# A change to a kernel

A Trainium2 kernel in raw Bass. Each change is traced through the code before it is run; then its result is given, and at the end why.

## The inputs

From the reference program:

~~~python
D_MODEL = 1024
BATCH = 1
SEQ = 512
DEPTH = 2
CTX_LEN = 256
GRID_W = 64
N_MOD = 6
RMS_EPS = 1e-6
NEG_INF = -1e30
D_POOL = D_MODEL // 2
POOL_WINDOWS = (2, 4, 8, 16)
D_POOL_GROUP = D_POOL // len(POOL_WINDOWS)
NA_HEAD_DIM = 64
D_NA = D_MODEL - D_POOL
NA_HEADS = D_NA // NA_HEAD_DIM
WIN_R = 8
WIN_C = 16
D_IN_EVEN = D_POOL + 3 * D_NA
RW_HEAD = 64
RW_HEADS = D_MODEL // RW_HEAD
DECAY_LORA = 64
AAA_LORA = 64
GATE_LORA = 128
GN_EPS = 64e-5
D_FF = 4 * D_MODEL
MEM_LEN = 256
HEAD_DIM = 64
N_CONV_GROUPS = 6
CONV_CH = N_CONV_GROUPS * HEAD_DIM
CONV_WIDTH = 31
N_Q_HEADS = 6
N_KV_HEADS = 2
SWA_Q = N_Q_HEADS * HEAD_DIM
SWA_KV = N_KV_HEADS * HEAD_DIM
WINDOW = 128
BLOCK = 128
N_MEM_HEADS = 4
MEM_W = N_MEM_HEADS * HEAD_DIM
D_MIX = CONV_CH + SWA_Q + MEM_W
D_IN = 2 * CONV_CH + SWA_Q + 2 * SWA_KV + MEM_W
D_FF_2 = 2816
ROPE_THETA = 10000.0
EPS = 1e-6
_drawn_inputs = setup_inputs
def setup_inputs(seed=0):
    out = dict(first_inputs(seed))
    for name, value in second_inputs(seed + 1).items():
        if name != "x":
            out[name + "_2"] = value
    return out
def setup_inputs(seed=0):
    import zlib
    import numpy as np
    out = dict(_drawn_inputs(seed))
    spreads = {}
    factors = {'ev_rpb': 8.0,
     'rw_w1': 8.0,
     'rw_w2': 8.0,
     'rw_a0': 3.79,
     'rw_a1': 4.809,
     'rw_a2': 4.802,
     'rw_kk': 3.08,
     'rw_lnb': 8.0,
     'ffn1_norm_2': 4.893,
     'mix_norm_2': 4.823,
     'conv_b_2': 2.883,
     'conv_ln_g_2': 4.988,
     'conv_ln_b_2': 5.543,
     'swa_q_norm_2': 8.0,
     'swa_k_norm_2': 8.0,
     'swa_sinks_2': 50.472,
     'mem_norm_2': 8.0,
     'mem_q_norm_2': 8.0,
     'mem_k_norm_2': 8.0,
     'ffn2_norm_2': 5.398}
    for name, (base, spread) in spreads.items():
        noise = np.random.default_rng([zlib.crc32(name.encode()), seed]).standard_normal(out[name].shape)
        drawn = base * np.exp(spread * noise) if base else spread * noise
        out[name] = jnp.asarray(drawn.astype(out[name].dtype))
    for name, factor in factors.items():
        out[name] = (out[name] * factor).astype(out[name].dtype)
    return out
~~~

## The kernel

This version passes the check below. Parts that the changes do not touch are left out, as marked.

~~~python
from collections import defaultdict
from contextlib import ExitStack
import numpy as np
import concourse.bass as bass
from concourse import mybir
P = 128
D = 1024
KD = D // P
LAT = 512
CTX = 256
TOK = LAT + CTX
FF1 = 4096
# ... lines 13 to 15 left out
C = 64
CHUNKS = TOK // C
CTX_CHUNKS = CTX // C
PAIRS = KD
# ... lines 20 to 25 left out
LEVELS = 6
# ... lines 27 to 167 left out
    half = C // 2
# ... lines 169 to 200 left out
def build_program(nc, panels, vecs, consts, x_in, c_in, mem_in, pool_w, bias, pos, window_in, out, x_save):
    npanels = panels.shape[0]
    with ExitStack() as ctx:
        def sb(name, shape, dt=F32):
            return ctx.enter_context(nc.sbuf_tensor(name, shape, dt))
        sems = {}
        def sem(name):
            if name not in sems:
                sems[name] = ctx.enter_context(nc.semaphore(name))
            return sems[name]
# ... lines 211 to 215 left out
        rstd = sb("rstd", [P, TOK])
# ... lines 217 to 222 left out
        ps = ctx.enter_context(nc.psum_tensor("ps", [P, 8, 512], F32))
# ... lines 224 to 232 left out
        X, H, Y = (area(o, KD, TOK) for o in (X0, H0, Y0))
# ... lines 234 to 259 left out
        def ccol(name, c=0, n=1):
            return const[:, CONST_AT[name] + c:CONST_AT[name] + c + n]
        ident = ccol("ident", 0, P)
        head_ones = ccol("head_ones", 0, P)
        rotate = ccol("rotate", 0, P)
        SEG2 = ((0, 384), (384, TOK))
# ... lines 266 to 272 left out
        def even_units():
            units = []
            for h in range(8):
                base, ch = C * (h % 2), h // 2
                for qt in range(TOK // P):
                    lat = qt < LAT // P
                    lo = 0 if lat else LAT
                    units.append(dict(
                        q=qT[base:base + C, ch, qt * P:(qt + 1) * P],
                        keys=[kT[base:base + C, ch, a:b] for a, b in ([(0, LAT)] if lat else []) + [(LAT, TOK)]],
                        bias=bias_sb[:, h % 2, (7 - 2 * qt) * 64:(7 - 2 * qt) * 64 + LAT] if lat else None,
                        bias_head=h, width=TOK - lo, sink=None,
                        values=[vN[:, t, h * C:(h + 1) * C] for t in range(lo // P, TOK // P)],
                        base=base, dest=Y[base:base + C, 4 + ch, qt * P:(qt + 1) * P]))
            return units
        def conformer_units(l):
            units = []
            for i in range(6):
                base, ch = C * (i % 2), i // 2
                for qb in range(LAT // P):
                    lo = max(0, qb - 1)
                    n = (qb + 1 - lo) * P
                    units.append(dict(
                        q=q2[base:base + C, ch, qb * P:(qb + 1) * P],
                        keys=[q2[base:base + C, 3, lo * P:(qb + 1) * P]],
                        bias=window[:, 2 * P - n:2 * P], bias_head=None, width=n,
                        sink=vcol(f"sinks{l}", Q_ORDER[i]),
                        values=[v2[:, t, (i % 2) * C:(i % 2 + 1) * C] for t in range(lo, qb + 1)],
                        base=base, dest=Y[base:base + C, 3 + ch, qb * P:(qb + 1) * P]))
            for h in range(4):
                base, ch = C * (h % 2), h // 2
                for qb in range(LAT // P):
                    units.append(dict(
                        q=q2[base:base + C, 4 + ch, qb * P:(qb + 1) * P],
                        keys=[mk2[base:base + C, ch, :]], bias=None, bias_head=None, width=CTX, sink=None,
                        values=[mv2[:, t, h * C:(h + 1) * C] for t in range(2)],
# ... lines 309 to 316 left out
        V = area(X0, CHUNKS, PAIRS, C)
# ... lines 318 to 328 left out
        chunk_decay = sb("chunk_decay", [P, 2, CHUNKS])
        WORK = ((Y0, 2 * UNIT), (RING0, 3 * PANEL))
        BLOCK = CHUNKS * C
        SET = 8 * BLOCK + 2 * LAT
        sets = []
        for o, _ in WORK:
            sets.append(dict(
                kr=area(o, CHUNKS, 2, C), bkn=area(o + 2 * BLOCK, CHUNKS, 2 * C),
                uv=area(o + 4 * BLOCK, CHUNKS, 2, C),
                bv=area(o + 6 * BLOCK, CHUNKS, C), xt=area(o + 7 * BLOCK, CHUNKS, C),
                gram=area(o + 8 * BLOCK, LAT // C, 2, C)))
        bk = area(Y0 + SET, CHUNKS, 2, C)
        couple = area(RING0 + SET, 2, CHUNKS, C)
        spare = [area(o + SET + 2 * BLOCK + k * TOK, TOK) for o, _ in WORK for k in range(4)]
        f_kk, f_a, f_inc, f_inv, f_kd = spare[0:5]
        chunked = lambda f: f.rearrange("p (c t) -> p c t", t=C)
        f_x, f_am, f_y1 = (chunked(f) for f in spare[5:8])
        v_turned = area(RING0 + SET + 2 * BLOCK + 4 * TOK, LAT)
        assert all(SET + 2 * BLOCK + 4 * TOK + LAT <= n for _, n in WORK)
        f_cs = square[:, 1, :]
        HALF = CHUNKS // 2
        E_HALF = float(np.exp(-0.5))
        JOBS = 2 * PAIRS
# ... lines 352 to 359 stand in the diff
            return ctx_first + lat if d == 0 else ctx_first[::-1] + lat[::-1]
        def two_banks(b, n=TOK):
# ... lines 362 to 374 stand in the diff
            e["load"]()
            e["mod"](0, 0, 4)
            e["gains"](0, 0)
            e["norm_mod"](0, 0)
# ... lines 379 to 381 left out
            e["project"](2, SEG2, Y, Z, "attn")
            e["post"](Z, 0, 1)
            e["norm_mod"](0, 2)
            e["mlp"](SEG2, True)
# ... lines 386 to 416 left out
            def more(name, k=1):
                n[name] += k
                return n[name]
            def one(name):
                n[name] += 1
                return 1
            return n, more, one
        @block.sync
        def _(sp):
# ... lines 426 to 491 left out
            model(dict(load=load, mod=mod, gains=skip, norm_mod=skip, even_in=even_in, attention=skip, project=project,
                       post=skip, mlp=mlp, odd_in=odd_in, features=skip, prepare=skip, state_in=skip, solve=skip, state_out=skip,
                       readout=skip, odd_out=odd_out, tables=skip, norm_vec=skip, swiglu=swiglu, half_step=skip,
                       mix_in=mix_in, conv=skip, store=store))
            assert len(ends) == npanels
        @block.gpsimd
        def _(pool):
# ... lines 499 to 502 left out
            def attention(units, l):
                heads = []
                for u, unit in enumerate(units):
                    h = unit["bias_head"]
                    if h is not None and h not in heads:
# ... lines 508 to 514 left out
                        pool.dma_start(bias_sb[:, h % 2, :], bias[h]).then_inc(sem(f"bias{h % 2}"), 16)
# ... lines 516 to 518 left out
                n["tile"] += hi - lo
            def odd_in():
                if 2 * KD > 0:
                    pool.wait_ge(sem("x_chunk"), 2 * KD)
# ... lines 523 to 535 stand in the diff
                    pool.wait_ge(sem("decayed"), more("decayed"))
# ... lines 537 to 552 stand in the diff
                pool.dma_start(X[:, :, 0:LAT], x_save).then_inc(sem("x_back"), 16)
                pool.dma_start(X[:, :, LAT:TOK], mem_in).then_inc(sem("mem_in"), 16)
            def tables():
                if 4 * KD > 0:
# ... lines 557 to 560 left out
            model(dict(load=load, mod=mod, gains=skip, norm_mod=skip, even_in=even_in, attention=attention, project=skip,
                       post=skip, mlp=skip, odd_in=odd_in, features=skip, prepare=prepare, state_in=skip, solve=skip, state_out=skip,
# ... lines 563 to 565 left out
        def _(pe):
# ... lines 567 to 577 left out
            def accumulate(dest, left, right, nk=KD, ready=None):
                for k in range(nk):
                    if ready:
                        pe.wait_ge(sem(ready), more(ready))
                    ins = pe.matmul(dest, left(k), right(k), start=(k == 0), stop=(k == nk - 1))
# ... lines 583 to 594 left out
            def sums(lhs, count, lo, hi, src="square"):
# ... lines 596 to 598 left out
                for c in range(count):
                    if src == "square":
                        pe.wait_ge(sem("square"), more("square"))
                    for a, b, bank in norm_banks(lo, hi):
                        right = square[:, n["sq"] % 2, a - lo:b - lo] if src == "square" else conv_y[:, c, :]
# ... lines 604 to 610 left out
            def mod(i, lo, hi):
                for _ in range(lo, hi):
                    w = panel()
                    bank = tile()
# ... lines 615 to 716 left out
            def odd_in():
                n["h_act"] += KD
                w = panel()
                columns(w, [0], K, SEG2, ready="mix")
                columns(w, [1], MIX, SEG2, ready="mix")
                columns(w, [2], K, SEG1, ready="mix")
                ready = "mix"
                for _ in range(2):
                    columns(panel(), range(4), MIX, SEG2, ready=ready)
                    ready = None
                ready = "mix"
                for h in range(2):
                    w = panel()
                    lo = C if h == 0 else 0
                    for c in range(CHUNKS):
# ... lines 732 to 744 left out
            def half(h):
                return slice(C * h, C * h + C)
            def features(j, i):
                p, d = divmod(j, 2)
# ... lines 749 to 757 stand in the diff
                        elif what == "decay":
# ... lines 759 to 778 stand in the diff
                        for h in range(2):
                            right = S["kr"][half(h), c, :, :] if c < LAT // C else S["kr"][half(h), c, 0:1, :]
                            wd = 2 * C if c < LAT // C else C
                            o = n_c * 2 * C
                            pe.matmul(ps[:, bank + h, o:o + wd], bk[half(h), c, :, :].rearrange("p a b -> p (a b)"),
# ... lines 784 to 820 stand in the diff
                        ins = pe.matmul(ps[half(h), bank, k * C:(k + 1) * C], left(b * HALF + k, h), right(b * HALF + k, h),
                                        start=True, stop=True)
                return ins
            def state_in(j, s):
                d = j % 2
                S, c = sets[d], chunk_order(d)[s]
                if s == 0:
                    pe.wait_ge(sem("inverse"), 2 * LEVELS * (j + 1))
                pe.wait_ge(sem("state"), more("state"))
                for h in range(2):
                    ins = pe.matmul(ps[half(h), 6, 0:C], S["kr"][half(h), c, 0, :], state[half(h), d, :],
                                    start=True, stop=True)
                ins.then_inc(sem("from_state"), one("from_state"))
            def solve(j, s):
                d = j % 2
                S, c = sets[d], chunk_order(d)[s]
                pe.wait_ge(sem("residual"), more("residual"))
                for h in range(2):
                    ins = pe.matmul(ps[half(h), 6, C:2 * C], S["xt"][half(h), c, :], w0_neg[half(h), d, :],
                                    start=True, stop=True)
                ins.then_inc(sem("solved"), one("solved"))
                if c < LAT // C:
                    if n["y"] > 0:
                        pe.wait_ge(sem("y_read"), n["y"])
                    for h in range(2):
                        pe.matmul(ps[half(h), 7, 0:C], state[half(h), d, :], S["kr"][half(h), c, 1, :],
                                  start=True, stop=False)
            def state_out(j, s):
                d = j % 2
                S, c = sets[d], chunk_order(d)[s]
                pe.wait_ge(sem("update"), more("update"))
                if s < CHUNKS - 1:
                    for h in range(2):
                        ins = pe.matmul(ps[half(h), 6, 2 * C:3 * C], S["bkn"][:, c, half(h)], S["uv"][:, c, h, :],
# ... lines 855 to 895 left out
            model(dict(load=load, mod=mod, gains=skip, norm_mod=norm_mod, even_in=even_in, attention=attention,
                       project=project, post=post, mlp=mlp, odd_in=odd_in, features=features, prepare=prepare, state_in=state_in,
                       solve=solve, state_out=state_out, readout=readout, odd_out=skip, tables=skip,
                       norm_vec=norm_vec, swiglu=swiglu, half_step=skip, mix_in=mix_in, conv=conv, store=skip))
        @block.scalar
        def _(act):
            n, more, one = counting()
            sigmoid_used = [0, 0]
            def load():
                act.wait_ge(sem("small_in"), 48)
                act.activation(silu_c[:, :, :], raw_c[:, :, :], ACT.Sigmoid).then_inc(sem("sigmoid_c"), one("sigmoid_c"))
                n["source"] = "load"
            def squares(src, count, lo, hi, ready):
# ... lines 909 to 917 left out
                act.activation(rstd[:, 0:hi - lo], rstd[:, 0:hi - lo], ACT.Sqrt).then_inc(sem("std"), one("std"))
# ... lines 919 to 930 left out
            def norm_mod(i, which):
# ... lines 932 to 937 left out
                for c in range(KD):
                    act.wait_ge(sem("scaled"), more("scaled"))
                    for v, (a, b) in enumerate(((0, LAT), (LAT, TOK))):
                        if b <= hi:
                            ins = act.activation(H[:, c, a:b], H[:, c, a:b], ACT.Identity,
                                                 bias=mod_col(i, 3 * (which // 2), v, c), scale=gain[:, i, which, v, c:c + 1])
# ... lines 944 to 958 left out
            def attention(units, l):
                base = n["unit"]
                for i in range(len(units) + 2):
                    if i < len(units):
# ... lines 963 to 965 left out
                        act.activation(probs[:, u % 3, 0:w], probs[:, u % 3, 0:w], ACT.Exp,
                                           bias=stat[:, 4 * (u % 3) + 1:4 * (u % 3) + 2],
                                           accum_out=stat[:, 4 * (u % 3) + 2:4 * (u % 3) + 3]).then_inc(sem("exped"), one("exped"))
                        if unit["sink"] is not None:
                            act.activation(stat[:, 4 * (u % 3) + 3:4 * (u % 3) + 4], unit["sink"], ACT.Exp,
                                               bias=stat[:, 4 * (u % 3) + 1:4 * (u % 3) + 2]).then_inc(sem("exped_sink"), one("exped_sink"))
                    if i >= 2:
# ... lines 973 to 977 left out
                        act.copy(probsT[:, u % 2, 0:w], turned_ps(w)).then_inc(sem("turned_copy"), one("turned_copy"))
# ... lines 979 to 1002 left out
            def swiglu():
                for kind, g in mlp_steps(len(FF2_GROUPS)):
# ... lines 1005 to 1007 left out
                    for c in range(FF2_GROUPS[g]):
# ... lines 1009 to 1013 left out
                        act.activation(sig[:, n["sig"] % 2, :], ps[:, n["tile"] % 4, :], ACT.Sigmoid).then_inc(sem("sigmoid"), one("sigmoid"))
# ... lines 1015 to 1019 left out
            def odd_in():
                base = n["tile"]
                n["tile"] += 5 + 16 + 2 * CHUNKS + 8
# ... lines 1023 to 1027 left out
                act.copy(a_in, square[:, 1, :]).then_inc(sem("lora"), one("lora"))
                act.activation(gate_in, rstd[:, 0:LAT], ACT.Sigmoid).then_inc(sem("lora"), one("lora"))
                if 3 > 0:
                    act.wait_ge(sem("lora"), 3)
            def half(h):
                return slice(C * h, C * h + C)
            def features(j, i):
                p, d = divmod(j, 2)
                for at_slot, what in FEATURE_SLOTS:
                    if at_slot != i or (what == "norm" and d == 1):
                        continue
                    if what == "norm":
                        act.wait_ge(sem("feature_dve"), more("feature_dve"))
# ... lines 1041 to 1050 stand in the diff
                        dest, bias = f_cs, vcol(f"w0{d}", p)
# ... lines 1052 to 1089 stand in the diff
                act.wait_ge(sem("solved"), more("solved"))
                for h in range(2):
                    ins = act.copy(S["uv"][half(h), c, h, :], ps[half(h), 6, C:2 * C])
                ins.then_inc(sem("update"), one("update"))
            def readout(p):
                act.wait_ge(sem("read_pe"), more("read_pe", 2))
                act.copy(v_turned, ps[:, 2, :]).then_inc(sem("read_act_v"), one("read_act_v"))
# ... lines 1097 to 1100 left out
                act.activation(rstd[:, 0:LAT], rstd[:, 0:LAT], ACT.Sqrt).then_inc(sem("read_act_root"), one("read_act_root"))
# ... lines 1102 to 1105 left out
            def mix_in(l):
                n["tile"] += 4
                base = n["tile"]
                for m in (1, 3, 5):
# ... lines 1110 to 1114 left out
                    act.activation(sig[:, n["sig"] % 2, :], ps[:, (base + m) % 4, :], ACT.Sigmoid).then_inc(sem("sigmoid"), one("sigmoid"))
# ... lines 1116 to 1120 left out
            def conv(l):
# ... lines 1122 to 1125 left out
                for c in range(3):
                    act.wait_ge(sem("conv_z"), more("conv_z"))
                    act.activation(sig[:, c % 2, :] if c < 2 else rstd[:, 0:LAT], conv_y[:, c, :], ACT.Sigmoid).then_inc(sem("conv_sigmoid"), one("conv_sigmoid"))
            skip = lambda *a: None
            model(dict(load=load, mod=mod, gains=skip, norm_mod=norm_mod, even_in=even_in, attention=attention,
                       project=project, post=post, mlp=mlp, odd_in=odd_in, features=features, prepare=prepare, state_in=skip, solve=solve,
                       state_out=skip, readout=readout, odd_out=skip, tables=tables, norm_vec=norm_vec, swiglu=swiglu,
                       half_step=half_step, mix_in=mix_in, conv=conv, store=skip))
        @block.vector
        def _(dve):
            n, more, one = counting()
            def settle(ins):
                ins.then_inc(sem("own"), one("own"))
                dve.wait_ge(sem("own"), n["own"])
# ... lines 1140 to 1148 left out
            def mod(i, lo, hi):
                for j in range(lo, hi):
                    bank = tile()
# ... lines 1152 to 1180 left out
            def norm_vec(lo, hi, name, l, src):
                r = inverse_root(KD, lo, hi, 1.0 / D, 1e-6)
                dest, signal = (X, "x_chunk") if name == "final_norm" else (H, "h_dve")
# ... lines 1184 to 1187 left out
            def copies(dest, ms, segs):
                for m in ms:
                    for a, b in segs:
                        dve.tensor_copy(dest[:, m, a:b], tile()[:, 0:b - a]).then_inc(sem("tile_free"), one("tile_free"))
# ... lines 1192 to 1239 left out
            def attention(units, l):
                base = n["unit"]
                scale = C ** -0.5
                for i in range(len(units) + 4):
                    if i < len(units):
# ... lines 1245 to 1251 left out
                        if unit["bias"] is not None:
                            wb = min(w, LAT)
                            if unit["bias_head"] is not None:
                                h = unit["bias_head"]
                                dve.wait_ge(sem(f"bias{h % 2}"), 16 * (h // 2 + 1))
                            ins = dve.scalar_tensor_tensor(S[:, 0:wb], raw[:, 0:wb], scale, unit["bias"], ALU.mult, ALU.add)
# ... lines 1258 to 1277 left out
                    if i >= 4:
# ... lines 1279 to 1281 left out
                        dve.tensor_copy(unit["dest"], ps[b:b + C, 6 + u % 2, 0:P]).then_inc(sem("attended"), one("attended"))
                n["unit"] += len(units)
            def project(count, segs, src, dest, ready):
                for c in range(4 * count):
                    for a, b in segs:
                        bank = tile()[:, 0:b - a]
# ... lines 1288 to 1306 left out
            def add_up(c, a, b, first):
                bank = tile()[:, 0:b - a]
                if first:
                    dve.tensor_copy(Y[:, c, a:b], bank).then_inc(sem("tile_free"), one("tile_free"))
                else:
                    dve.tensor_tensor(Y[:, c, a:b], bank, Y[:, c, a:b], ALU.add).then_inc(sem("tile_free"), one("tile_free"))
            def mlp(segs, beside):
                for step, (kind, g) in enumerate(mlp_steps(len(FF1_GROUPS))):
                    if beside and step in MOD_STEPS:
                        mod(1, 2 * (step - MOD_STEPS[0]), 2 * (step - MOD_STEPS[0]) + 2)
                    for c in range(8):
                        for a, b in segs:
                            if kind == "up":
                                bank = tile()[:, 0:b - a]
                                dve.wait_ge(sem("relu"), more("relu"))
                                hid = hidden1[g % 2][:, c, a:b]
                                dve.tensor_tensor(hid, hid, bank, ALU.mult).then_inc(sem("tile_free"), one("tile_free"))
                            else:
                                add_up(c, a, b, g == 0)
            def swiglu():
                for kind, g in mlp_steps(len(FF2_GROUPS)):
                    for c in range(8 if kind == "down" else FF2_GROUPS[g]):
                        if kind == "up":
                            bank = tile()
                            dve.wait_ge(sem("sigmoid"), more("sigmoid"))
                            hid = hidden2[g % 2][:, c, :]
                            dve.tensor_tensor(hid, bank, sig[:, n["sig"] % 2, :], ALU.mult).then_inc(sem("tile_free"), one("tile_free"))
# ... lines 1334 to 1344 left out
            def odd_in():
# ... lines 1346 to 1353 left out
                def mix(mu, dest, hi):
                    for c in range(KD):
                        dve.scalar_tensor_tensor(dest[:, c, 0:hi], XX[:, c, 0:hi], vcol(f"mu{mu}", c), H[:, c, 0:hi],
                                                     ALU.mult, ALU.add).then_inc(sem("mix"), one("mix"))
                def raw(dest, segs):
                    for a, b in segs:
                        dve.tensor_copy(dest[:, a:b], tile()[:, 0:b - a]).then_inc(sem("tile_free"), one("tile_free"))
                mix(1, K, TOK)
                mix(4, MIX, TOK)
                raw(square[:, 0, :], SEG2)
                mix(5, K, LAT)
                raw(square[:, 1, :], SEG2)
                mix(2, MIX, TOK)
                raw(rstd[:, :], SEG1)
                copies(K, range(8), SEG2)
# ... lines 1369 to 1372 left out
                for lo in (C, 0):
                    for c in range(CHUNKS):
# ... lines 1375 to 1379 left out
                settle(dve.memset(chunked(reset[:, :])[:, :, 0:1], 0.0))
            def half(h):
                return slice(C * h, C * h + C)
            def each_chunk(m, count):
                return m.unsqueeze(1).broadcast_to([m.shape[0], count, m.shape[1]])
            def features(j, i):
                p, d = divmod(j, 2)
                inv, b, kd = chunked(f_inv), chunked(f_a), chunked(f_kd)
                for at_slot, what in FEATURE_SLOTS:
                    if at_slot != i:
                        continue
# ... lines 1391 to 1402 stand in the diff
                        dve.tensor_tensor_scan(line, reset[:, :], line, 0.0, ALU.mult, ALU.add).then_inc(
                            sem("running"), one("running"))
                    elif what == "rate":
                        dve.wait_ge(sem("feature_read"), more("feature_read", 2))
                        settle(dve.tensor_scalar(f_kd, f_a, vcol("ka", p), omka[:, p:p + 1], ALU.mult, ALU.add))
                        settle(dve.tensor_tensor(f_kd, f_kd, K[:, p, :], ALU.mult))
                        if d == 0:
                            settle(dve.tensor_copy(k_sum, f_kd[:, 0:LAT]))
# ... lines 1411 to 1416 stand in the diff
                        dve.tensor_tensor(bk[half(h), :, h, :], b[half(h)], inv[half(h)], ALU.mult)
                elif i == KEY_SLOT + 1:
                    for h in range(2):
# ... lines 1420 to 1426 stand in the diff
                inc, kk = chunked(f_inc), chunked(f_kk)
                lower = "level" if d == 0 else "level_t"
                if i == 0:
                    to, of = (slice(1, C), slice(0, C - 1)) if d == 0 else (slice(0, C - 1), slice(1, C))
                    e = slice(0, 1) if d == 0 else slice(C - 1, C)
                    last = slice(C - 1, C) if d == 0 else slice(0, 1)
                    dve.tensor_tensor(S["kr"][:, :, 0, to], kk[:, :, to], inc[:, :, of], ALU.mult)
                    dve.tensor_copy(S["kr"][:, :, 0, e], kk[:, :, e])
                    dve.tensor_tensor(S["kr"][:, 0:lat, 1, :], chunked(R[:, p, :]), inc[:, 0:lat, :], ALU.mult)
                    dve.tensor_copy(chunk_decay[:, d, :].unsqueeze(2), inc[:, :, last]).then_inc(
# ... lines 1437 to 1440 left out
                elif 1 <= i <= GRAMS:
# ... lines 1442 to 1444 left out
                    for h in range(2):
                        raw = ps[:, 2 * (g % 2) + h, 0:4 * C].rearrange("p (a b) -> p a b", a=2)
                        if c < lat:
                            dve.tensor_tensor(S["gram"][:, c:c + 2, h, :], raw[:, :, C:2 * C],
                                              each_chunk(ccol("gram_mask", 2 * C * d + C, C), 2), ALU.mult)
                        ins = dve.tensor_tensor(couple[:, h, c:c + 2, :], raw[:, :, 0:C],
                                                each_chunk(ccol("gram_mask", 2 * C * d, C), 2), ALU.mult)
                    ins.then_inc(sem("gram_read"), one("gram_read"))
                elif i == INVERSE:
                    dve.wait_ge(sem("gram_copied"), more("gram_copied", GRAMS))
# ... lines 1455 to 1478 stand in the diff
                if s == 0:
                    dve.memset(state[:, d, :], 0.0).then_inc(sem("state"), one("state"))
                dve.wait_ge(sem("state"), n["state"])
                dve.tensor_scalar(state_dec[:, d, :], state[:, d, :], chunk_decay[:, d, c:c + 1], None, ALU.mult)
                dve.wait_ge(sem("from_state"), more("from_state"))
                dve.scalar_tensor_tensor(w0_neg[:, d, :], ps[:, 6, 0:C], -1.0, S["bv"][:, c, :], ALU.mult,
                                             ALU.add).then_inc(sem("residual"), one("residual"))
            def state_out(j, s):
                d = j % 2
                S, c = sets[d], chunk_order(d)[s]
                if s < CHUNKS - 1:
# ... lines 1490 to 1501 left out
            def readout(p):
# ... lines 1503 to 1507 left out
                dve.tensor_scalar(rstd[:, 0:LAT], ps[:, 4, :], 1.0 / C, 64e-5, ALU.mult, ALU.add).then_inc(sem("read_dve"), one("read_dve"))
# ... lines 1509 to 1511 left out
                settle(dve.reciprocal(rstd[:, 0:LAT], rstd[:, 0:LAT]))
# ... lines 1513 to 1606 left out
        bias=pack_bias(a["ev_rpb"][0]),
# ... lines 1608 to 1618 left out
~~~

## The check

Each version is built for the chip and then run in the instruction-level simulator with its race detector on. The run must end, and the outputs must be finite and agree with the reference within bounds. A version can fail by a data race, a semaphore race, a deadlock, NaN or inf, wrong values, a read of memory that it has not written, or a refusal by the build. The simulator fills memory that was never written with NaN and refuses most reads of bytes that still belong to an earlier tile.

## Change 1, to the kernel above

~~~diff
--- before.py
+++ after.py
@@ -352,8 +352,11 @@
         GRAMS = CHUNKS // 2
         INVERSE = GRAMS + 2
         FEATURE_SLOTS = ((9, "norm"), (12, "decay"), (15, "rate"))
+        ROOT_SLOT = 10
         EXPONENT_SLOT = 18
         KEY_SLOT = 21
+        SLOTS = [(i, b) for i in range(INVERSE + 1 + 3 * (LEVELS - 1))
+                 for b in range(2 if i == INVERSE - 1 or i > INVERSE else 1)]
         def chunk_order(d):
             ctx_first = list(range(LAT // C, CHUNKS))
             lat = list(range(LAT // C))
@@ -362,13 +365,16 @@
             return ps[:, b:b + 2, :].rearrange("p a b -> p (a b)")[:, 0:n]
         def job_steps(e):
             for t in range(JOBS + 2):
-                for slot in range(3 * CHUNKS):
-                    if t < JOBS:
+                k = 0
+                for slot, b in SLOTS:
+                    if t < JOBS and b == 0:
                         e["features"](t, slot)
-                    if 0 <= t - 2:
-                        e[("state_in", "solve", "state_out")[slot % 3]](t - 2, slot // 3)
                     if 0 <= t - 1 < JOBS:
-                        e["prepare"](t - 1, slot)
+                        e["prepare"](t - 1, slot, b)
+                    if 0 <= t - 2 and slot > 2 and k < 3 * CHUNKS:
+                        e[("state_in", "solve", "state_out")[k % 3]](t - 2, k // 3)
+                        k += 1
+                assert t < 2 or k == 3 * CHUNKS
                 if t >= 3 and t % 2 == 1:
                     e["readout"]((t - 3) // 2)
         def model(e):
@@ -523,13 +529,14 @@
                 pool.dma_start(x_save, X[:, :, 0:LAT]).then_inc(sem("x_saved"), 16)
             def half(h):
                 return slice(C * h, C * h + C)
-            def mask_couplings(j, level):
+            def mask_couplings(j, level, dest, chunks):
                 upper = "level_t" if j % 2 == 0 else "level"
                 for h in range(2):
-                    m = ccol(upper, C * level, C)[half(h), :].unsqueeze(1).broadcast_to([C, CHUNKS, C])
-                    ins = pool.tensor_tensor(f_am[half(h)], couple[half(h), h, :, :], m, ALU.mult)
+                    d = dest[half(h), chunks]
+                    m = ccol(upper, C * level, C)[half(h), :].unsqueeze(1).broadcast_to(list(d.shape))
+                    ins = pool.tensor_tensor(d, couple[half(h), h, chunks, :], m, ALU.mult)
                 ins.then_inc(sem("masked"), one("masked"))
-            def prepare(j, i):
+            def prepare(j, i, b):
                 p, d = divmod(j, 2)
                 if i == 0:
                     uv = sets[d]["uv"]
@@ -537,16 +544,19 @@
                     for h, lo in ((0, C), (1, 0)):
                         ins = pool.tensor_copy(uv[lo:lo + C, :, h, :], V[lo:lo + C, :, p, :])
                     ins.then_inc(sem("values"), one("values"))
+                elif 1 <= i <= GRAMS:
+                    pool.wait_ge(sem("gram_read"), more("gram_read"))
+                    pair = slice(2 * (i - 1), 2 * i)
+                    mask_couplings(j, 0, sets[d]["xt"], pair)
                 elif i == INVERSE:
-                    pool.wait_ge(sem("gram_read"), more("gram_read", GRAMS))
-                    mask_couplings(j, 0)
-                    pool.wait_ge(sem("started"), more("started"))
-                    mask_couplings(j, 1)
+                    if (LEVELS - 1) * j > 0:
+                        pool.wait_ge(sem("first_product"), 2 * (LEVELS - 1) * j)
+                    mask_couplings(j, 1, f_am, slice(0, CHUNKS))
                 elif INVERSE < i <= INVERSE + 3 * (LEVELS - 2):
                     level, q = divmod(i - INVERSE - 1, 3)
-                    if q == 1:
+                    if q == 1 and b == 0:
                         pool.wait_ge(sem("first_product"), 2 * ((LEVELS - 1) * j + level + 1))
-                        mask_couplings(j, level + 2)
+                        mask_couplings(j, level + 2, f_am, slice(0, CHUNKS))
             def odd_out():
                 if PAIRS > 0:
                     pool.wait_ge(sem("r_out"), PAIRS)
@@ -749,9 +759,9 @@
                 for at_slot, what in FEATURE_SLOTS:
                     if at_slot != i or (what == "norm" and d == 1):
                         continue
-                    for a, b in SEG2:
-                        if n["feature_pe"] > 0:
-                            pe.wait_ge(sem("feature_read"), n["feature_pe"])
+                    for bank, (a, b) in zip((4, 5), SEG2):
+                        if n["feature_pe"] - 1 > 0:
+                            pe.wait_ge(sem("feature_read"), n["feature_pe"] - 1)
                         if what == "norm":
                             pe.wait_ge(sem("key_square"), more("key_square"))
                             left, right = head_ones, square[:, 0, a:b]
@@ -759,20 +769,22 @@
                             left, right = lora2[half(d), 0, p * P:(p + 1) * P], decay_in[half(d), a:b]
                         else:
                             left, right = lora2[half(d), 1, p * P:(p + 1) * P], a_in[half(d), a:b]
-                        pe.matmul(ps[:, 5, 0:b - a], left, right, start=True, stop=True).then_inc(
+                        pe.matmul(ps[:, bank, 0:b - a], left, right, start=True, stop=True).then_inc(
                             sem("feature_pe"), one("feature_pe"))
-            def prepare(j, i):
+            def prepare(j, i, b):
                 p, d = divmod(j, 2)
                 S = sets[d]
                 if 1 <= i <= GRAMS:
                     g = i - 1
                     if g == 0:
+                        if n["feature_pe"] > 0:
+                            pe.wait_ge(sem("feature_read"), n["feature_pe"])
                         pe.wait_ge(sem("keys"), more("keys"))
                         pe.wait_ge(sem("decayed"), more("decayed"))
                     if GRAMS * j + g - 1 > 0:
                         pe.wait_ge(sem("gram_read"), GRAMS * j + g - 1)
-                    if GRAMS * j + g > 0:
-                        pe.wait_ge(sem("gram_copied"), GRAMS * j + g)
+                    if GRAMS * j + g - 1 > 0:
+                        pe.wait_ge(sem("gram_copied"), GRAMS * j + g - 1)
                     bank = 2 * (g % 2)
                     pair = (2 * g, 2 * g + 1)
                     for n_c, c in enumerate(pair):
@@ -784,37 +796,35 @@
                                       right.rearrange("p a b -> p (a b)"), start=True, stop=True)
                     for n_c, c in enumerate(pair):
                         for h in range(2):
-                            pe.matmul(ps[half(h), 4, n_c * C:(n_c + 1) * C], S["kr"][half(h), c, 0, :], bk[half(h), c, h, :],
+                            pe.matmul(ps[half(h), 4 + g % 2, n_c * C:(n_c + 1) * C], S["kr"][half(h), c, 0, :], bk[half(h), c, h, :],
                                       start=True, stop=True)
                     for n_c, c in enumerate(pair):
                         o = (1 + n_c) * P
-                        ins = pe.transpose(ps[:, 4, o:o + P], bk[:, c, :, :].rearrange("p a b -> p (a b)"), ident)
+                        ins = pe.transpose(ps[:, 4 + g % 2, o:o + P], bk[:, c, :, :].rearrange("p a b -> p (a b)"), ident)
                     ins.then_inc(sem("gram"), one("gram"))
                 elif i == INVERSE - 1:
-                    pe.wait_ge(sem("values"), more("values"))
+                    pe.wait_ge(sem("values"), j + 1)
                     pe.wait_ge(sem("gram_read"), GRAMS * (j + 1))
                     pe.wait_ge(sem("gram_copied"), GRAMS * (j + 1))
-                    for b in range(2):
-                        batch(b, b, lambda c, h: couple[half(1 - h), h, c, :], lambda c, h: S["uv"][half(1 - h), c, h, :]
-                              ).then_inc(sem("value_product"), one("value_product"))
-                elif INVERSE < i <= INVERSE + 3 * (LEVELS - 1):
+                    batch(b, b, lambda c, h: couple[half(1 - h), h, c, :], lambda c, h: S["uv"][half(1 - h), c, h, :]
+                          ).then_inc(sem("value_product"), one("value_product"))
+                elif i > INVERSE:
                     level, q = divmod(i - INVERSE - 1, 3)
-                    for b in range(2):
-                        if q == 0:
-                            if b == 0:
-                                pe.wait_ge(sem("masked"), (LEVELS) * j + level + 2)
-                            pe.wait_ge(sem("inverse"), 2 * (LEVELS * j + level) + b + 1)
-                            pe.wait_ge(sem("values_read"), 2 * j + b + 1)
-                            batch(b, b, lambda c, h: f_am[half(h), c, :], lambda c, h: f_x[half(h), c, :]).then_inc(
-                                sem("first_product"), one("first_product"))
-                        elif q == 1:
-                            pe.wait_ge(sem("first_copied"), more("first_copied"))
-                            if level < LEVELS - 2:
-                                batch(2 + b, b, lambda c, h: S["xt"][half(h), c, :], lambda c, h: f_y1[half(h), c, :]
-                                      ).then_inc(sem("second_product"), one("second_product"))
-                        else:
-                            batch(b, b, lambda c, h: f_y1[half(h), c, :], lambda c, h: S["xt"][half(h), c, :]).then_inc(
-                                sem("third_product"), one("third_product"))
+                    if q == 0:
+                        if b == 0:
+                            pe.wait_ge(sem("masked"), (GRAMS + LEVELS - 1) * j + GRAMS + level + 1)
+                        pe.wait_ge(sem("inverse"), 2 * (LEVELS * j + level) + b + 1)
+                        pe.wait_ge(sem("values_read"), 2 * j + b + 1)
+                        batch(b, b, lambda c, h: f_am[half(h), c, :], lambda c, h: f_x[half(h), c, :]).then_inc(
+                            sem("first_product"), one("first_product"))
+                    elif q == 1:
+                        pe.wait_ge(sem("first_copied"), more("first_copied"))
+                        if level < LEVELS - 2:
+                            batch(2 + b, b, lambda c, h: S["xt"][half(h), c, :], lambda c, h: f_y1[half(h), c, :]
+                                  ).then_inc(sem("second_product"), one("second_product"))
+                    else:
+                        batch(b, b, lambda c, h: f_y1[half(h), c, :], lambda c, h: S["xt"][half(h), c, :]).then_inc(
+                            sem("third_product"), one("third_product"))
             def batch(bank, b, left, right):
                 for k in range(HALF):
                     for h in range(2):
@@ -1041,10 +1051,9 @@
                         for a, b in SEG2:
                             act.activation(square[:, 0, a:b], f_kk[:, a:b], ACT.Square).then_inc(
                                 sem("key_square"), one("key_square"))
+                        for bank, (a, b) in zip((4, 5), SEG2):
                             act.wait_ge(sem("feature_pe"), more("feature_pe"))
-                            act.copy(rstd[:, a:b], ps[:, 5, 0:b - a]).then_inc(sem("feature_read"), one("feature_read"))
-                        act.wait_ge(sem("feature_dve"), more("feature_dve"))
-                        act.activation(rstd[:, :], rstd[:, :], ACT.Sqrt).then_inc(sem("key_root"), one("key_root"))
+                            act.copy(rstd[:, a:b], ps[:, bank, 0:b - a]).then_inc(sem("feature_read"), one("feature_read"))
                         continue
                     if what == "decay":
                         act.wait_ge(sem("exponents"), 2 * j) if j > 0 else None
@@ -1052,38 +1061,37 @@
                     else:
                         act.wait_ge(sem("keys"), j) if j > 0 else None
                         dest, bias = f_a, vcol(f"a0{d}", p)
-                    for a, b in SEG2:
+                    for bank, (a, b) in zip((4, 5), SEG2):
                         act.wait_ge(sem("feature_pe"), more("feature_pe"))
-                        act.activation(dest[:, a:b], ps[:, 5, 0:b - a], ACT.Sigmoid, bias=bias).then_inc(
+                        act.activation(dest[:, a:b], ps[:, bank, 0:b - a], ACT.Sigmoid, bias=bias).then_inc(
                             sem("feature_read"), one("feature_read"))
+                if i == ROOT_SLOT and d == 0:
+                    act.wait_ge(sem("feature_dve"), more("feature_dve"))
+                    act.activation(rstd[:, :], rstd[:, :], ACT.Sqrt).then_inc(sem("key_root"), one("key_root"))
                 if i == EXPONENT_SLOT:
                     act.wait_ge(sem("running"), more("running"))
                     act.wait_ge(sem("decayed"), j) if j > 0 else None
                     act.wait_ge(sem("keys"), j) if j > 0 else None
                     act.activation(f_inc, f_cs, ACT.Exp, scale=-E_HALF).then_inc(sem("exponents"), one("exponents"))
                     act.activation(f_inv, f_cs, ACT.Exp, scale=E_HALF).then_inc(sem("exponents"), one("exponents"))
-            def prepare(j, i):
+            def prepare(j, i, b):
                 p, d = divmod(j, 2)
                 S = sets[d]
                 if 1 <= i <= GRAMS:
                     c = 2 * (i - 1)
                     act.wait_ge(sem("gram"), more("gram"))
-                    bank = ps[:, 4, :]
+                    bank = ps[:, 4 + (i - 1) % 2, :]
                     act.copy(S["bkn"][:, c:c + 2, :], bank[:, P:3 * P].rearrange("p (a b) -> p a b", a=2))
                     act.copy(f_x[:, c:c + 2, :], bank[:, 0:P].rearrange("p (a b) -> p a b", a=2)).then_inc(
                         sem("gram_copied"), one("gram_copied"))
                 elif i == INVERSE - 1:
-                    for b in range(2):
-                        act.wait_ge(sem("value_product"), more("value_product"))
-                        act.mul(S["bv"][:, b * HALF:(b + 1) * HALF, :], chunked(ps[:, b, 0:HALF * C]), -1.0).then_inc(
-                            sem("values_read"), one("values_read"))
-                elif INVERSE < i <= INVERSE + 3 * (LEVELS - 1):
-                    level, q = divmod(i - INVERSE - 1, 3)
-                    if q == 0:
-                        for b in range(2):
-                            act.wait_ge(sem("first_product"), more("first_product"))
-                            act.copy(f_y1[:, b * HALF:(b + 1) * HALF, :], chunked(ps[:, b, 0:HALF * C])).then_inc(
-                                sem("first_copied"), one("first_copied"))
+                    act.wait_ge(sem("value_product"), more("value_product"))
+                    act.mul(S["bv"][:, b * HALF:(b + 1) * HALF, :], chunked(ps[:, b, 0:HALF * C]), -1.0).then_inc(
+                        sem("values_read"), one("values_read"))
+                elif i > INVERSE and (i - INVERSE - 1) % 3 == 0:
+                    act.wait_ge(sem("first_product"), more("first_product"))
+                    act.copy(f_y1[:, b * HALF:(b + 1) * HALF, :], chunked(ps[:, b, 0:HALF * C])).then_inc(
+                        sem("first_copied"), one("first_copied"))
             def solve(j, s):
                 d = j % 2
                 S, c = sets[d], chunk_order(d)[s]
@@ -1391,12 +1399,6 @@
                     if what == "norm" and d == 0:
                         dve.tensor_scalar(f_kk, K[:, p, :], vcol("kk", p), None, ALU.mult).then_inc(
                             sem("feature_dve"), one("feature_dve"))
-                        dve.wait_ge(sem("feature_read"), more("feature_read", 2))
-                        dve.tensor_scalar(rstd[:, :], rstd[:, :], 1e-24, None, ALU.max).then_inc(
-                            sem("feature_dve"), one("feature_dve"))
-                        dve.wait_ge(sem("key_root"), more("key_root"))
-                        settle(dve.reciprocal(rstd[:, :], rstd[:, :]))
-                        settle(dve.tensor_tensor(f_kk, f_kk, rstd[:, :], ALU.mult))
                     elif what == "decay":
                         dve.wait_ge(sem("feature_read"), more("feature_read", 2))
                         line = f_cs if d == 0 else f_cs[:, ::-1]
@@ -1411,6 +1413,16 @@
                         else:
                             settle(dve.tensor_tensor(k_sum, k_sum, f_kd[:, 0:LAT], ALU.add))
                         settle(dve.tensor_tensor(f_a, f_kk, f_a, ALU.mult))
+                if i == ROOT_SLOT and d == 0:
+                    dve.wait_ge(sem("feature_read"), more("feature_read", 2))
+                    dve.tensor_scalar(rstd[:, :], rstd[:, :], 1e-24, None, ALU.max).then_inc(
+                        sem("feature_dve"), one("feature_dve"))
+                elif i in (ROOT_SLOT + 1, ROOT_SLOT + 2) and d == 0:
+                    if i == ROOT_SLOT + 1:
+                        dve.wait_ge(sem("key_root"), more("key_root"))
+                    a, z = SEG2[i - ROOT_SLOT - 1]
+                    settle(dve.reciprocal(rstd[:, a:z], rstd[:, a:z]))
+                    settle(dve.tensor_tensor(f_kk[:, a:z], f_kk[:, a:z], rstd[:, a:z], ALU.mult))
                 if i == KEY_SLOT:
                     dve.wait_ge(sem("exponents"), more("exponents", 2))
                     for h in range(2):
@@ -1420,7 +1432,7 @@
                         ins = dve.tensor_tensor(bk[half(h), :, 1 - h, :], kd[half(h)], inv[half(h)], ALU.mult)
                     ins.then_inc(sem("keys"), one("keys"))
                     dve.wait_ge(sem("keys"), n["keys"])
-            def prepare(j, i):
+            def prepare(j, i, b):
                 p, d = divmod(j, 2)
                 S = sets[d]
                 lat = LAT // C
@@ -1455,24 +1467,22 @@
                     settle(dve.scalar_tensor_tensor(f_x, f_x, -1.0, each_chunk(ccol(lower, 0, C), CHUNKS), ALU.mult, ALU.mult))
                     dve.tensor_tensor(f_x, f_x, each_chunk(ccol("ident2", 0, C), CHUNKS), ALU.add).then_inc(
                         sem("inverse"), one("inverse"))
-                    dve.wait_ge(sem("masked"), LEVELS * j + 1)
-                    dve.tensor_tensor(S["xt"], each_chunk(ccol("ident2", 0, C), CHUNKS), f_am, ALU.subtract).then_inc(
-                        sem("started"), one("started"))
-                    dve.wait_ge(sem("started"), n["started"])
-                    dve.sem_inc(sem("inverse"), one("inverse"))
-                elif INVERSE < i <= INVERSE + 3 * (LEVELS - 1):
+                    dve.wait_ge(sem("masked"), (GRAMS + LEVELS - 1) * j + GRAMS)
+                    dve.tensor_tensor(S["xt"], each_chunk(ccol("ident2", 0, C), CHUNKS), S["xt"], ALU.subtract).then_inc(
+                        sem("inverse"), one("inverse"))
+                    dve.wait_ge(sem("inverse"), n["inverse"])
+                elif i > INVERSE:
                     level, q = divmod(i - INVERSE - 1, 3)
-                    for b in range(2):
-                        chunks = slice(b * HALF, (b + 1) * HALF)
-                        if q == 1 and level < LEVELS - 2:
-                            dve.wait_ge(sem("second_product"), more("second_product"))
-                            settle(dve.tensor_tensor(f_x[:, chunks, :], f_x[:, chunks, :], chunked(ps[:, 2 + b, 0:HALF * C]),
-                                                     ALU.subtract))
-                        elif q == 2:
-                            dve.wait_ge(sem("third_product"), more("third_product"))
-                            dve.tensor_tensor(S["xt"][:, chunks, :], S["xt"][:, chunks, :], chunked(ps[:, b, 0:HALF * C]),
-                                              ALU.subtract).then_inc(sem("inverse"), one("inverse"))
-                            dve.wait_ge(sem("inverse"), n["inverse"])
+                    chunks = slice(b * HALF, (b + 1) * HALF)
+                    if q == 1 and level < LEVELS - 2:
+                        dve.wait_ge(sem("second_product"), more("second_product"))
+                        settle(dve.tensor_tensor(f_x[:, chunks, :], f_x[:, chunks, :], chunked(ps[:, 2 + b, 0:HALF * C]),
+                                                 ALU.subtract))
+                    elif q == 2:
+                        dve.wait_ge(sem("third_product"), more("third_product"))
+                        dve.tensor_tensor(S["xt"][:, chunks, :], S["xt"][:, chunks, :], chunked(ps[:, b, 0:HALF * C]),
+                                          ALU.subtract).then_inc(sem("inverse"), one("inverse"))
+                        dve.wait_ge(sem("inverse"), n["inverse"])
             def state_in(j, s):
                 d = j % 2
                 S, c = sets[d], chunk_order(d)[s]
~~~

### Trace

1. The diff in order, with CHUNKS=12, HALF=6, GRAMS=6, INVERSE=8, LEVELS=6.
 - Constants: `ROOT_SLOT`, `SLOTS`.
 - `job_steps`: walks (slot, b), puts prepare before state steps, and counts state steps with `k`.
 - Pool: `mask_couplings` takes a destination. Level 0 goes into `sets[d]["xt"]` per pair, level 1 into `f_am`; semaphores `gram_read`, `first_product`, `masked`.
 - PE features: banks 4 and 5, wait `feature_read` one behind.
 - PE prepare: bank `4 + g % 2`, `gram_copied` one later, batches split by b, new `masked` target.
 - ACT: norm copies from banks 4/5, square root moved to slot 10, gram copies from two banks, b split.
 - DVE: norm tail moved to slots 10, 11, 12; `xt` formed in place; `started` and `sem_inc` gone; b split.

2. Slot count. `range(INVERSE + 1 + 3 * (LEVELS - 1))` is 24 slots. Slot 7 and slots 9..23 have two entries, so there are 24+1+15 = 40. From slot 3 on, 37 entries remain. `k < 36` stops after 36, at slot 23 b=0, so the assert holds. Features run on b == 0 only, with the largest slot used 22. All four `prepare` definitions take b, and the skips take any arguments.

3. Do calls made twice count twice? Slots 0, 1..6 and 8 have one entry. `pe.wait_ge(sem("values"), j + 1)` replaces `more`, matching one Pool increment per job. The Pool's q==1 mask has `b == 0`. DVE and ACT take one product per entry: `value_product` 2, `first_product` 10 per job. Balanced.

4. `masked`: the Pool gives 6 at slots 1..6, one at slot 8, and one each at slots 10, 13, 16, 19, which is 11 = GRAMS+LEVELS-1. DVE waits for 11j+6 before reading xt. PE waits for 11j+6+level+1: level 0 needs 7 (mask 1), level 4 needs 11 (mask 5). Exact at both ends.

5. `inverse`: DVE gives two at slot 8, now both on instructions, then ten, total 12 = 2*LEVELS. PE level 0 b=0 needs 12j+1 (f_x ready); b=1 needs 12j+2 (xt ready). The second product, which reads xt, follows b=1 on PE. State's `2 * LEVELS * (j + 1)` still fits.

6. Can the Pool write xt while an older job reads it? At j, set d last served job j-2, whose state steps run at t=j; prepare(j) runs at t=j+1. The last `solve` reads xt on PE before PE issues the grams of j. The Pool waits `gram_read`, and DVE's increment follows its reading of those gram banks. The Trainium skill's PSUM page states that matmuls start and complete in program order, so the chain solve, gram, `gram_read`, Pool closes it. DVE's own wait on `gram` falls in left-out lines; the passing kernel already reads bank contents there.

7. Are the bytes and shapes right? At i=1 `pair` is 0:2, at i=6 it is 10:12. DVE wrote `couple[:, h, c:c + 2, :]` for that pair before the increment. Destination, source and mask are all [64, 2, 64] in SBUF, legal for the Pool. All twelve chunks on both halves are written before DVE subtracts in place, elementwise on identical patterns.

8. f_am: level 1 is written at slot 8 after `first_product` reaches 10j, so every earlier PE read of it is over. DVE no longer reads it, so dropping the `started` wait leaves no reader open. Level 2 is written after 2*(5j+1), which covers both b of level 0. The middle trip, level 2 at slot 16, waits 10j+6 and writes mask 4. Sound.

9. Feature banks. n before each matmul: 0, 1 give no wait; n=2 waits `feature_read` 1 (bank 4's reader), n=3 waits 2 (bank 5's). Pairs keep parity throughout. At slot 9, are grams of job t-1 still in banks 4/5? PE waited `gram_copied` 6(j+1) at slot 7. In the other direction, g == 0 waits `feature_read` for all n, before g=1 touches bank 5. Both closed.

10. Gram banks: g=2 waits `gram_copied` 6j+1, the reader of bank 4 at g=0. g=5 waits 6j+4, bank 5's g=3. g=0 waits 6j-1, covering the previous g=4. ACT indexes `4 + (i - 1) % 2`, equal to `4 + g % 2`. Width is 3P = 384 columns of 512. No two engines meet in one bank here.

11. Readout uses bank 4 after t odd. Its preceding feature reader is ACT at slot 15; ACT's later f_y1 copies raise `first_copied`, which PE awaits at slots 19 and 22. The skill describes ScalarE's queue as strict FIFO, so this orders bank 4. In the other direction g=0 waits `decayed`, which DVE raises after its readout. Whether the readout also reads bank 5 is in left-out lines.

12. Norm chain. DVE slot 9 writes f_kk; ACT squares two disjoint segments, PE multiplies each, ACT copies both. Slot 10: DVE awaits two `feature_read`, clamps, raises `feature_dve`; ACT takes the root. Slot 11: DVE awaits `key_root` and finishes 0:384; slot 12 finishes 384:768, after the decay scan. DVE first uses normalised f_kk at slot 15. `feature_read` totals 6 or 4 per job on both sides, consumed in order. Readout also uses rstd, at odd t, whereas this runs at even t; ACT's slot 9 wait on `feature_dve`, which DVE raises after its readout, keeps the copies into rstd behind it.

13. Split solver banks: the first product into bank b waits `inverse` for that b and `values_read`; the third waits both `first_copied`; the second's banks 2+b were read by settled DVE steps before the `inverse` that gates the next level. f_y1 is overwritten only after the next `first_product`, which follows the third product on PE. Ordered.

14. Cycle check: every engine walks the same (slot, b) list, and each wait found names an earlier entry or the same entry in a fixed engine order (slot 10: DVE clamp, ACT root). No cycle appears.

15. Weighing: no fault follows. The riskiest new access is the Pool's early write of xt, closed by `pool.wait_ge(sem("gram_read"), more("gram_read"))`. The unseen readout lines leave a little doubt about bank 5. The forecast is a pass.

Verdict before the run: it passes the check (chance of passing: 85 in 100).

### Result

The version passed the check.

## Why change 1 passed

A near version deadlocked:

~~~text
DeadlockException: Deadlock detected!
simulate(): machine quiescent with 21 timeline(s) still parked — deadlock:
  core 0 I-161: parked on SemWait { wait: SyncWait { sync_type: semaphore, id: 107, ant_name: Some("r_out"), wait_mode: sem_ge_imm, wait_value: Some(8), wait_reg: None }, receive_overhead_ns: 0 }
  core 0 I-20591: parked on SemWait { wait: SyncWait { sync_type: semaphore, id: 145, ant_name: Some("value_product"), wait_mode: sem_ge_imm, wait_value: Some(2), wait_reg: None }, receive_overhead_ns: 8 }
[cut]
~~~

From that version to this one:

~~~diff
--- before.py
+++ after.py
@@ -804,5 +804,5 @@
                     ins.then_inc(sem("gram"), one("gram"))
                 elif i == INVERSE - 1:
-                    pe.wait_ge(sem("values"), more("values"))
+                    pe.wait_ge(sem("values"), j + 1)
                     pe.wait_ge(sem("gram_read"), GRAMS * (j + 1))
                     pe.wait_ge(sem("gram_copied"), GRAMS * (j + 1))
~~~

The easiest place to break is the split of slot 7, `i == INVERSE - 1`, into two entries. `SLOTS` gives that slot b=0 and b=1, so anything advanced by `more` inside it advances twice per job. The Pool gives `values` only once per job, at `i == 0`: `ins.then_inc(sem("values"), one("values"))`. The changed line `pe.wait_ge(sem("values"), j + 1)` asks for 1 on both visits of job 0, for 2 on both visits of job 1, and so on.

The near version kept `more("values")` there. In job 0 it asks for 1 at b=0, then 2 at b=1. The second increment belongs to job 1. The Pool reaches it only after its job 0 entry at slot 10, which waits for `first_product` 2, and PE issues those products after slot 7. That closes a cycle.

The message fits: a wait on `value_product` for 2 is parked, which is ACT's b=1 wait in job 0, since PE issued only the b=0 batch. The wait on `r_out` for 8 is downstream. The printed part does not show PE's own parked wait. The code leaves only the one on `values`: PE's b=1 entry asks `gram_read` and `gram_copied` for the same totals that b=0 already met. The rule comes from the code: a wait's total must not exceed the increments that can be made before it.

The trace in hindsight. Step 3 decided it: it asked whether twice-called code counts twice, and found that `j + 1` matches "one Pool increment per job". The near version's deadlock confirms that this was the real risk. Step 14 is the companion, though it states the absence of a cycle only generally. Steps 6 and 11 rested partly on left-out lines: DVE's wait on `gram`, and whether the readout also reads bank 5. The pass settles those doubts for the simulator's checks; no run shows them on a chip. Step 15 named the Pool's early write of `xt` as riskiest; its `gram_read` wait does order it, but the near version failed at the `values` count instead.

To carry over. When a loop entry is split so that a branch runs twice per job, recount each wait in it that uses a running counter against an increment still made once per job.
